# A change to a kernel

A Trainium2 kernel in Tile for eight cores. Each change is traced through the code before it is run; then its result is given, and at the end why.

## The inputs

From the reference program:

~~~python
D_MODEL = 1024
BATCH = 1
SEQ = 512
DEPTH = 2
N_MIXERS = 2
N_A = (DEPTH + 1) // 2
N_B = DEPTH // 2
D_FF = 2816
LRU_WIDTH = D_MODEL
LRU_HEADS = 16
LRU_HEAD_DIM = LRU_WIDTH // LRU_HEADS
LRU_C = 8.0
CONV_WIDTH = 4
SG_WIDTH = D_MODEL
SG_HEADS = 8
SG_HEAD_DIM = SG_WIDTH // SG_HEADS
CHUNK = 128
NORM_EPS = 1e-6
kernel_name = "hybrid_rglru_chunked_gmlp_macaron"
_drawn_inputs = setup_float32
def setup_float32(seed: int = 0) -> dict:
    key = jax.random.key(0)
    ks = jax.random.split(key, 32)
    f32 = jnp.float32
    def nrm(k, shape, fan_in):
        return jax.random.normal(k, shape, f32) * (fan_in ** -0.5)
    def gain(k, shape):
        return 1.0 + 0.05 * jax.random.normal(k, shape, f32)
    def small(k, shape):
        return 0.01 * jax.random.normal(k, shape, f32)
    x = jax.random.normal(ks[0], (BATCH, SEQ, D_MODEL), f32)
    a0 = jax.random.uniform(ks[14], (N_A, LRU_WIDTH), f32, 0.9, 0.999)
    p0 = a0 ** (1.0 / LRU_C)
    rec_lambda = jnp.log(p0) - jnp.log1p(-p0)
    return {
        "x": x,
        "ffn1_norm": gain(ks[1], (DEPTH, D_MODEL)),
        "ffn1_w_in": nrm(ks[2], (DEPTH, D_MODEL, 2 * D_FF), D_MODEL),
        "ffn1_w_out": nrm(ks[3], (DEPTH, D_FF, D_MODEL), D_FF),
        "mix_norm": gain(ks[4], (DEPTH, D_MODEL)),
        "ffn2_norm": gain(ks[5], (DEPTH, D_MODEL)),
        "ffn2_w_in": nrm(ks[6], (DEPTH, D_MODEL, 2 * D_FF), D_MODEL),
        "ffn2_w_out": nrm(ks[7], (DEPTH, D_FF, D_MODEL), D_FF),
        "rec_w_in": nrm(ks[8], (N_A, D_MODEL, 2 * LRU_WIDTH), D_MODEL),
        "rec_conv_w": nrm(ks[9], (N_A, CONV_WIDTH, LRU_WIDTH), CONV_WIDTH),
        "rec_conv_b": small(ks[10], (N_A, LRU_WIDTH)),
        "rec_gate_a_w": nrm(ks[11], (N_A, LRU_HEADS, LRU_HEAD_DIM, LRU_HEAD_DIM), LRU_HEAD_DIM),
        "rec_gate_a_b": small(ks[12], (N_A, LRU_HEADS, LRU_HEAD_DIM)),
        "rec_gate_x_w": nrm(ks[13], (N_A, LRU_HEADS, LRU_HEAD_DIM, LRU_HEAD_DIM), LRU_HEAD_DIM),
        "rec_gate_x_b": small(ks[15], (N_A, LRU_HEADS, LRU_HEAD_DIM)),
        "rec_lambda": rec_lambda,
        "rec_w_out": nrm(ks[16], (N_A, LRU_WIDTH, D_MODEL), LRU_WIDTH),
        "sg_w_in": nrm(ks[17], (N_B, D_MODEL, 2 * SG_WIDTH), D_MODEL),
        "sg_v_norm": gain(ks[18], (N_B, SG_WIDTH)),
        "sg_w_s": nrm(ks[19], (N_B, SG_HEADS, CHUNK, CHUNK), CHUNK),
        "sg_b_s": 1.0 + 0.1 * jax.random.normal(ks[20], (N_B, SG_HEADS, CHUNK), f32),
        "sg_w_out": nrm(ks[21], (N_B, SG_WIDTH, D_MODEL), SG_WIDTH),
        "final_norm": gain(ks[22], (D_MODEL,)),
    }
def setup_float32(seed=0):
    import zlib
    import numpy as np
    out = dict(_drawn_inputs(seed))
    spreads = {}
    factors = {'rec_gate_a_b': 48.25, 'rec_gate_x_b': 32.603, 'sg_v_norm': 3.62}
    for name, (base, spread) in spreads.items():
        noise = np.random.default_rng([zlib.crc32(name.encode()), seed]).standard_normal(out[name].shape)
        drawn = base * np.exp(spread * noise) if base else spread * noise
        out[name] = __import__('jax').numpy.asarray(drawn.astype(out[name].dtype))
    for name, factor in factors.items():
        out[name] = (out[name] * factor).astype(out[name].dtype)
    return out
def setup_inputs():
    return {k: jnp.asarray(v).astype(jnp.bfloat16) for k, v in setup_float32(0).items()}
~~~

## The kernel

This version passes the check below. Parts that the changes do not touch are left out, as marked.

~~~python
from concourse import mybir
import concourse.bass as bass
from concourse.masks import make_identity
BF = mybir.dt.bfloat16
F32 = mybir.dt.float32
I32 = mybir.dt.int32
ALU = mybir.AluOpType
ACTF = mybir.ActivationFunctionType
AX = mybir.AxisListType
NCH = 4
T = 128
D = 1024
KT = 8
FF = 352
EPS = 1e-6
NS = 6
MAGIC = 1597463007.0
GROUP = [list(range(8))]
ALL = ("core_a", "core_b", "hbm")
def input_shard_spec():
    return {
        "ffn1_w_out": (None, ALL, None),
        "ffn2_w_out": (None, ALL, None),
        "rec_conv_w": (None, None, ALL),
        "rec_conv_b": (None, ALL),
        "rec_gate_a_w": (None, ALL, None, None),
        "rec_gate_a_b": (None, ALL, None),
        "rec_gate_x_w": (None, ALL, None, None),
        "rec_gate_x_b": (None, ALL, None),
        "rec_lambda": (None, ALL),
        "rec_w_out": (None, ALL, None),
        "sg_v_norm": (None, ALL),
        "sg_w_s": (None, ALL, None, None),
        "sg_b_s": (None, ALL, None),
        "sg_w_out": (None, ALL, None),
    }
class Buf:
    def __init__(self, pool, tag, shape, dt, bufs):
        self.pool, self.tag, self.shape, self.dt, self.bufs = pool, tag, shape, dt, bufs
# ... lines 40 to 44 left out
class Op:
    __slots__ = ("eng", "dur", "fn", "deps", "lat", "key", "bufs", "end", "n", "succ", "ready", "idx", "tail")
class Plan:
    SAME = {"PE": 0.0, "ACT": 0.13, "DVE": 0.13, "POOL": 0.06, "SP": 0.0}
    def __init__(self):
        self.ops = []
    def op(self, eng, dur, fn, deps=(), bufs=(), lat=0.0, c=0, bonus=0.0):
        o = Op()
        o.eng, o.dur, o.fn, o.lat = eng, dur, fn, lat
        o.deps = [d for d in deps if d is not None]
        o.bufs = list(bufs)
        for b in o.bufs:
            b.users += 1
        o.key = bonus - 5.0 * c
        o.end = None
        o.succ = []
        o.idx = len(self.ops)
        self.ops.append(o)
        return o
    def _delay(self, a, b):
        if a.eng == b.eng and a.lat == 0.0:
            return self.SAME[a.eng]
        return 0.2 + a.lat
    def run(self):
        for o in self.ops:
            o.n = len(o.deps)
            o.ready = 0.0
            for d in o.deps:
                d.succ.append(o)
        for o in reversed(self.ops):
            o.tail = o.dur + max([self._delay(o, s) + s.tail for s in o.succ], default=0.0)
        cand = [o for o in self.ops if o.n == 0]
        free = {e: 0.0 for e in self.SAME}
        slots = {}
        left = {}
        releases = []
        now = 0.0
        done = 0
        events = []
        while done < len(self.ops):
            for r in [r for r in releases if r[0] <= now + 1e-9]:
                slots[r[1]] -= 1
                releases.remove(r)
            progressed = True
            while progressed:
                progressed = False
                for e in free:
                    if free[e] > now + 1e-9:
                        continue
                    best = None
                    for o in cand:
                        if o.eng != e or o.ready > now + 1e-9:
                            continue
                        need = {}
                        for b in o.bufs:
                            if not b.taken:
                                need[b.tag] = need.get(b.tag, 0) + 1
                        lim = {b.tag: b.bufs for b in o.bufs}
                        if any(slots.get(t, 0) + k > lim[t] for t, k in need.items()):
                            continue
                        if best is None or o.tail + o.key > best.tail + best.key:
                            best = o
                    if best is None:
                        continue
                    o = best
                    cand.remove(o)
                    for b in o.bufs:
                        if not b.taken:
                            b.taken = True
                            slots[b.tag] = slots.get(b.tag, 0) + 1
                            b.t = b.pool.tile(b.shape, b.dt, name=b.tag, tag=b.tag, bufs=b.bufs)
                            left[id(b)] = b.users
                    o.fn()
                    o.end = now + o.dur
                    free[e] = o.end
                    for b in o.bufs:
                        left[id(b)] -= 1
                        if left[id(b)] == 0:
                            releases.append((o.end + 0.2, b.tag))
                            events.append(o.end + 0.2)
                    events.append(o.end)
                    for s in o.succ:
                        s.n -= 1
                        t = o.end + self._delay(o, s)
                        s.ready = max(s.ready, t)
                        if s.n == 0:
                            cand.append(s)
                            events.append(s.ready)
                    done += 1
                    progressed = True
            later = [t for t in events if t > now + 1e-9]
            if not later:
                assert done == len(self.ops), "schedule stuck"
                break
            now = min(later)
            events = later
        return max(o.end + o.lat for o in self.ops)
# ... lines 142 to 168 stand in the diff
        win[key] = wp.tile([128, KT, 2, 384], BF, name=f"wi_{key}")
        wout[key] = wp.tile([128, 3, D], BF, name=f"wo_{key}")
    for key in ("rec", "sg"):
        mwin[key] = wp.tile([128, KT, 2, 128], BF, name=f"mwi_{key}")
        mwout[key] = wp.tile([128, D], BF, name=f"mwo_{key}")
# ... lines 174 to 242 stand in the diff
    dve.memset(epst[:], 0.0)
    hi = 1.02519989013671875e-3
    dve.memset(epst[0:1, :], hi)
    dve.memset(epst[32:33, :], EPS * D - hi)
    gw = wp.tile([128, 256], BF, name="gw")
    dve.memset(gw[:], 0.0)
    one1 = wp.tile([1, 128], BF, name="one1")
    dve.memset(one1[:], 1.0)
    rbuf = wp.tile([128, 3 + NCH * T], BF, name="rbuf")
    dve.memset(rbuf[:, 0:3], 0.0)
# ... lines 253 to 259 stand in the diff
    wsm = wp.tile([128, 128], BF, name="wsm")
    wsT = wp.tile([128, 128], BF, name="wsT")
    cdiag = wp.tile([128, 4, 128], BF, name="cdiag")
    adst = [[wp.tile([128, 8, 128], BF, name=f"ad{s}_{c}") for c in range(NCH)] for s in range(2)]
    gdst = [[wp.tile([128, 8, 128], BF, name=f"gd{s}_{c}") for c in range(NCH)] for s in range(2)]
    odst = [gdst[(NS - 1) % 2][c][:].rearrange("p r f -> p (r f)") for c in range(NCH)]
    sdst = [wp.tile([128, 8], F32, name=f"sd_{c}") for c in range(NCH)]
    def ad(s, c):
        return adst[s % 2][c]
# ... lines 269 to 287 stand in the diff
            cc.wait_inc(sem, inc, acquire=[dst_ap])
        def rsqrt(v, dep, p, n, c, bonus, vbufs):
            cost = 0.065 + n / 960.0
            y = B("rsy0" + str(n), [p, n], I32, 3)
            o = P.op("DVE", cost, lambda: dve.tensor_scalar(y[:], v().bitcast(I32), -0.5, MAGIC, ALU.mult, ALU.add),
                     [dep], [y] + vbufs, c=c, bonus=bonus)
            yap = lambda y=y: y[:].bitcast(F32)
            yb = y
            for it in range(2):
                t, t2, yn = (B(f"rs{q}{it}_{n}", [p, n], F32, 3) for q in "abc")
                o = P.op("DVE", cost, lambda t=t, yap=yap: dve.tensor_tensor(t[:], yap(), yap(), ALU.mult),
                         [o], [t, yb], c=c, bonus=bonus)
                o = P.op("DVE", cost, lambda t=t, t2=t2: dve.scalar_tensor_tensor(t2[:], t[:], -0.5, v(), ALU.mult, ALU.mult),
                         [o], [t, t2] + vbufs, c=c, bonus=bonus)
                o = P.op("DVE", cost, lambda t2=t2, yn=yn, yap=yap: dve.scalar_tensor_tensor(
                    yn[:], t2[:], 1.5, yap(), ALU.add, ALU.mult), [o], [t2, yn, yb], c=c, bonus=bonus)
                yb = yn
                yap = lambda yn=yn: yn[:]
            return yb, o
        wm = PB("y", [128, 512])
        P.op("PE", 3.5, lambda: [pe.matmul(wm[:], warm[:, 0:128], warm[:], start=True, stop=True) for _ in range(8)], [], [wm], bonus=1000)
        np1 = PB("m", [128, 16], BF)
        o = P.op("PE", 0.1, lambda: pe.transpose(np1[:], n1[:], ident[0:16, 0:16]), [], [np1], bonus=900)
# ... lines 311 to 362 stand in the diff
        osp = P.op("ACT", 2.8, rec_params, [p_ready])
        def rec_params2():
            dve.tensor_scalar(sp2[:], sp2[:], 2.0, None, ALU.mult)
            dve.tensor_scalar(hb[:, 0:1], col("ba"), 0.5, None, ALU.mult)
            dve.tensor_scalar(hb[:, 1:2], col("bx"), 0.5, None, ALU.mult)
            for i in range(2):
                for h in range(2):
                    dve.tensor_copy(gw[h * 64:(h + 1) * 64, i * 128 + h * 64:i * 128 + (h + 1) * 64],
                                    gwr[h * 64:(h + 1) * 64, i, :])
# ... lines 372 to 378 stand in the diff
        o = P.op("PE", 0.1, lambda: pe.transpose(wsp[:], wsm[:], ident[:]), [o], [wsp])
        def sgp():
            dve.tensor_copy(wsT[:], wsp[:])
# ... lines 382 to 389 stand in the diff
            evs = []
            for half in range(2):
                y = PB("y", [128, 4, 128])
                def mm(half=half, y=y):
                    for m in range(4):
                        mo = (half * 4 + m) * 128
                        for k in range(nk):
                            lhsT = w[:, k, mo:mo + 128] if nk > 1 else w[:, mo:mo + 128]
                            pe.matmul(y[:, m, :], lhsT, acts(k), start=(k == 0), stop=(k == nk - 1))
                o = P.op("PE", 4 * nk * 0.067, mm, [dep], [y, a], c=c)
                def ev(half=half, y=y):
                    yv = ysend[:].rearrange("p s (m t) -> p m s t", m=KT)
                    act_.activation(yv[:, half * 4:(half + 1) * 4], y[:].rearrange("p m (s t) -> p m s t", s=8),
                                    ACTF.Copy, scale=scale)
                evs.append(P.op("ACT", 0.48, ev, [o], [y, ysend], c=c, bonus=2))
            return P.op("POOL", 0.1, lambda: send(ysend[:], ad(s, c)[:], rearrange="R p S f -> S p R f"),
                        evs, [ysend], lat=1.5, c=c, bonus=20)
        def in_proj(s, c, deps, w, gu, m, ps, sl):
            def mm():
                for k in range(KT):
                    pe.matmul(sl(ps), w[:, k, gu, m * 128:(m + 1) * 128], rhs(s, c, k), start=(k == 0), stop=(k == KT - 1))
            return P.op("PE", KT * 0.067, mm, deps, [ps], c=c)
        def ffn(s, c, key, scale, deps):
            w = win[key]
            g = PB("g", [128, 3, 128])
            u = PB("u", [128, 3, 128])
            og = [in_proj(s, c, deps, w, 0, m, g, lambda ps, m=m: ps[:, m, :]) for m in range(3)]
            ou = [in_proj(s, c, deps + og, w, 1, m, u, lambda ps, m=m: ps[:, m, :]) for m in range(3)]
            sg = B("sgt", [128, 3, 128], F32, 2)
            a = B("act", [128, 3, 128], BF, 2)
            o = P.op("ACT", 0.4, lambda: act_.activation(sg[:], g[:], ACTF.Silu), og, [g, sg], c=c)
            o = P.op("DVE", 0.47, lambda: dve.tensor_tensor(a[:], sg[:], u[:], ALU.mult), [o] + ou, [sg, u, a], c=c, bonus=2)
            return out_proj(s, c, o, a, lambda k: a[:, k, :], wout[key], 3, scale)
        def gelu2(ps, sl, dep, nm, odt, c):
            x2, z, z2, th = (B(nm + q, [128, T]) for q in ("x2", "z", "z2", "th"))
            g2 = B(nm + "g2", [128, T], odt)
            o = P.op("ACT", 0.16, lambda: act_.activation(x2[:], sl(ps), ACTF.Square), [dep], [ps, x2], c=c)
            o = P.op("ACT", 0.2, lambda: act_.activation(z[:], x2[:], ACTF.Copy, scale=0.044715, bias=1.0), [o], [x2, z], c=c)
            o = P.op("DVE", 0.2, lambda: dve.tensor_tensor(z2[:], z[:], sl(ps), ALU.mult), [o], [z, z2, ps], c=c)
            o = P.op("ACT", 0.2, lambda: act_.activation(th[:], z2[:], ACTF.Tanh, scale=0.7978845608028654), [o], [z2, th], c=c)
            o = P.op("DVE", 0.2, lambda: dve.scalar_tensor_tensor(g2[:], th[:], 1.0, sl(ps), ALU.add, ALU.mult), [o], [th, ps, g2], c=c)
            return g2, o
        scan_dep = [None]
        def rec(s, c, deps):
            w = mwin["rec"]
            ps = PB("g", [128, 2, 128])
            opr = in_proj(s, c, deps, w, 1, 0, ps, lambda p: p[:, 1, :])
            opy = in_proj(s, c, deps + [opr], w, 0, 0, ps, lambda p: p[:, 0, :])
            off = 3 + c * T
            o = P.op("ACT", 0.16, lambda: act_.activation(rbuf[:, off:off + T], ps[:, 1, :], ACTF.Copy), [opr], [ps], c=c)
            gp = PB("u", [128, 3, 128])
            def conv():
                for j in range(4):
                    b = off - 3 + j
                    pe.matmul(gp[:, 2, :], cdiag[:, j, :], rbuf[:, b:b + T], start=(j == 0), stop=(j == 3))
            o = P.op("PE", 0.27, conv, [o, rec_ready], [gp], c=c, bonus=5)
            rcb = B("rcb", [128, T], BF)
            orc = P.op("ACT", 0.16, lambda: act_.activation(rcb[:], gp[:, 2, :], ACTF.Identity, bias=col("conv_b")), [o], [gp, rcb], c=c)
            def gates():
                for i in range(2):
                    pe.matmul(gp[:, i, :], gw[:, i * 128:(i + 1) * 128], rcb[:], start=True, stop=True)
            ogt = P.op("PE", 0.14, gates, [orc], [gp, rcb], c=c, bonus=5)
            ta, tx, tp, tpc, r1a, r1, av, y0, tx1, m1 = (B(q, [128, T]) for q in ("ta", "tx", "tp", "tpc", "r1a", "r1", "av", "qy0", "tx1", "m1"))
            o = P.op("ACT", 0.16, lambda: act_.activation(ta[:], gp[:, 0, :], ACTF.Tanh, bias=hb[:, 0:1], scale=0.5), [ogt], [gp, ta], c=c, bonus=2)
            otp = P.op("ACT", 0.2, lambda: act_.activation(tp[:], ta[:], ACTF.Tanh, bias=sp2[:], scale=sp2[:]), [o], [ta, tp], c=c, bonus=2)
            otx = P.op("ACT", 0.16, lambda: act_.activation(tx[:], gp[:, 1, :], ACTF.Tanh, bias=hb[:, 1:2], scale=0.5), [ogt], [gp, tx], c=c)
            o = P.op("POOL", 0.27, lambda: pool.tensor_scalar(tx1[:], tx[:], 1.0, None, ALU.add), [otx], [tx, tx1], c=c)
            om1 = P.op("POOL", 0.4, lambda: pool.tensor_tensor(m1[:], tx1[:], rcb[:], ALU.mult), [o], [tx1, m1, rcb], c=c)
            otc = P.op("DVE", 0.14, lambda: dve.tensor_scalar(tpc[:], tp[:], 0.0, None, ALU.max), [otp], [tp, tpc], c=c)
            o = P.op("DVE", 0.14, lambda: dve.tensor_scalar(r1a[:], tpc[:], 1.0, None, ALU.add), [otc], [tpc, r1a], c=c)
            or1 = P.op("DVE", 0.2, lambda: dve.reciprocal(r1[:], r1a[:]), [o], [r1a, r1], c=c)
            oav = P.op("POOL", 0.27, lambda: pool.tensor_scalar(av[:], r1[:], 2.0, -1.0, ALU.mult, ALU.add), [or1], [r1, av], c=c)
            om2 = P.op("DVE", 0.2, lambda: dve.tensor_tensor(m1[:], m1[:], r1[:], ALU.mult), [or1, om1], [r1, m1], c=c)
            y, oy = rsqrt(lambda: tpc[:], otc, 128, T, c, 0, [tpc])
            w1 = B("w1", [128, T])
            bx = B("bx", [128, T])
            o = P.op("DVE", 0.2, lambda: dve.tensor_tensor(w1[:], tpc[:], y[:], ALU.mult), [oy], [tpc, y, w1], c=c)
            o = P.op("DVE", 0.2, lambda: dve.tensor_tensor(bx[:], m1[:], w1[:], ALU.mult), [o, om2], [m1, w1, bx], c=c)
            osc = P.op("DVE", 0.3, lambda: dve.tensor_tensor_scan(
                hscan[c][:], av[:], bx[:], 0.0 if c == 0 else hscan[c - 1][:, T - 1:T], ALU.mult, ALU.add),
                [o, oav, scan_dep[0]], [av, bx], c=c)
            scan_dep[0] = osc
            g2, og = gelu2(ps, lambda p: p[:, 0, :], opy, "ry", F32, c)
            a = B("ract", [128, T], BF)
            o = P.op("DVE", 0.2, lambda: dve.scalar_tensor_tensor(a[:], g2[:], 0.5, hscan[c][:], ALU.mult, ALU.mult), [osc, og], [g2, a], c=c)
            return out_proj(s, c, o, a, lambda k: a[:], mwout["rec"], 1, 1.0)
        def sgm(s, c, deps):
            w = mwin["sg"]
            ps = PB("g", [128, 2, 128])
            opv = in_proj(s, c, deps, w, 1, 0, ps, lambda p: p[:, 1, :])
            opu = in_proj(s, c, deps + [opv], w, 0, 0, ps, lambda p: p[:, 0, :])
            vt, ov = gelu2(ps, lambda p: p[:, 1, :], opv, "sv", BF, c)
            v2 = PB("u", [128, 128], BF)
            ot = P.op("PE", 0.1, lambda: pe.transpose(v2[:], vt[:], ident[:]), [ov], [vt, v2], c=c, bonus=5)
            junk, st, ms = B("sjunk", [128, T]), B("st", [128, 1]), B("sms", [128, 1])
            o = P.op("ACT", 0.2, lambda: act_.activation(junk[:], v2[:], ACTF.Square, scale=0.5 / 32.0, accum_out=st[:]), [ot], [v2, junk, st], c=c)
            o = P.op("POOL", 0.1, lambda: send(st[:], sdst[c][:], repeat="R p f -> S p (R f)"), [o], [st], lat=1.3, c=c, bonus=20)
            u2, ou = gelu2(ps, lambda p: p[:, 0, :], opu, "ry", F32, c)
            o = P.op("DVE", 0.1, lambda: dve.tensor_reduce(ms[:], sdst[c][:], AX.X, ALU.add), [o], [ms], c=c)
            ms2 = B("sms2", [128, 1])
            o = P.op("DVE", 0.07, lambda: dve.tensor_scalar(ms2[:], ms[:], EPS, None, ALU.add), [o], [ms, ms2], c=c)
            rstd, o = rsqrt(lambda: ms2[:], o, 128, 1, c, 0, [ms2])
            vn = B("svn", [128, T], BF)
            o = P.op("DVE", 0.2, lambda: dve.scalar_tensor_tensor(vn[:], v2[:], rstd[:], gvh[:], ALU.mult, ALU.mult), [o, sg_ready], [v2, rstd, vn], c=c)
            sps = PB("m", [128, 128])
            def spat():
                pe.matmul(sps[:], one1[:], bs[:], start=True, stop=False)
                pe.matmul(sps[:], vn[:], wsT[:], start=False, stop=True)
            o = P.op("PE", 0.15, spat, [o], [sps, vn], c=c, bonus=5)
            a = B("ract", [128, T], BF)
            o = P.op("DVE", 0.2, lambda: dve.scalar_tensor_tensor(a[:], u2[:], 0.5, sps[:], ALU.mult, ALU.mult), [o, ou], [u2, sps, a], c=c)
            return out_proj(s, c, o, a, lambda k: a[:], mwout["sg"], 1, 1.0)
        def owner(s, c, gname, gl, dep):
            bn = 8
            d = ad(s, c)
            t1, t2, t3 = B("t1", [128, 4, 128], BF), B("t2", [128, 2, 128]), B("t3", [128, 128])
            h = hown[c]
            o = P.op("DVE", 0.335, lambda: dve.tensor_tensor(t1[:], d[:, 0:4], d[:, 4:8], ALU.add), [dep], [t1], c=c, bonus=bn)
            o = P.op("DVE", 0.335, lambda: dve.tensor_tensor(t2[:], t1[:, 0:2], t1[:, 2:4], ALU.add), [o], [t1, t2], c=c, bonus=bn)
# ... lines 509 to 520 stand in the diff
            def nmm():
                pe.matmul(nps[:], ones[:], epst[:], start=True, stop=False)
                for k in range(KT):
                    pe.matmul(nps[:], ones[:], sq[:, k, :], start=False, stop=(k == KT - 1))
            o = P.op("PE", 0.3, nmm, [osq], [nps, sq], c=c, bonus=bn + 10)
            rstd, o = rsqrt(lambda: nps[:], o, 128, 16, c, bn, [nps])
            hn = B("hnsend", [128, KT, 16], BF, 3)
            o = P.op("DVE", 0.2, lambda: dve.tensor_tensor(
                hn[:], hg[:], rstd[:].unsqueeze(1).broadcast_to([128, KT, 16]), ALU.mult), [o, ohg], [hn, hg, rstd], c=c, bonus=bn)
            return P.op("POOL", 0.1, lambda: send(hn[:].rearrange("p k t -> p (k t)"), gd(s, c)[:], repeat="R p f -> S p R f"),
                        [o], [hn], lat=1.5, c=c, bonus=20)
        def final(c, sq, osq, hg, ohg):
            bn = 8
            nps = PB("m", [16, 1])
            def nmm():
                pe.matmul(nps[:], epst[:], ones[:, 0:1], start=True, stop=False)
                for k in range(KT):
                    pe.matmul(nps[:], sq[:, k, :], ones[:, 0:1], start=False, stop=(k == KT - 1))
            o = P.op("PE", 0.3, nmm, [osq], [nps, sq], c=c, bonus=bn + 10)
            rstd, o = rsqrt(lambda: nps[:], o, 16, 1, c, bn, [nps])
            op = PB("m", [16, D], BF)
            def tr():
                for k in range(KT):
                    pe.transpose(op[:, k * 128:(k + 1) * 128], hg[:, k, :], ident[:])
            ot = P.op("PE", 0.55, tr, [ohg], [op, hg], c=c, bonus=bn + 10)
            ob = B("ob", [16, D], BF)
            oa = P.op("DVE", 0.55, lambda: dve.tensor_scalar(ob[:, 0:512], op[:, 0:512], rstd[:], None, ALU.mult), [o, ot], [op, ob, rstd], c=c, bonus=bn)
# ... lines 548 to 557 stand in the diff
            o = ffn(2, c, "f20", 0.5, [o, wl["f20"]])
            o = owner(2, c, "ffn1_norm", 1, o)
            o = ffn(3, c, "f11", 0.5, [o, wl["f11"]])
            o = owner(3, c, "mix_norm", 1, o)
            o = sgm(4, c, [o, wl["sg"]])
# ... lines 563 to 566 stand in the diff
~~~

## The check

Each version is built for the chip and then run in the instruction-level simulator with its race detector on. The run must end, and the outputs must be finite and agree with the reference within bounds. A version can fail by a data race, a semaphore race, a deadlock, NaN or inf, wrong values, a read of memory that it has not written, or a refusal by the build. The simulator fills memory that was never written with NaN and refuses most reads of bytes that still belong to an earlier tile. Tile gives a tile its slot at its first write; tiles of one tag take their slots in the order in which the code first writes them, while other ready work may be reordered; a deadlock over slots is found when the kernel is built. The race detector takes semaphore waits and drains, with what follows from them, as order. Queue order serves between TensorE's matmuls and transposes, except in the row-tile case below; on another engine it does not order a compute instruction's write after an earlier compute instruction's read, whatever the distance. It also counts as data races, when nothing orders them, two engines on one PSUM bank and 32-partition quadrant, reads included; two matmuls from different row tiles of one tiling mode into one bank and quadrant; and two Pool instructions in which different Q7 cores both read or both write the same 16 partitions, the cores being counted from each operand's start partition. A wait on an engine's compute instruction covers its earlier compute instructions. Most reads of SBUF or PSUM bytes last written under another tensor's name are refused, padding included.

## Change 1, to the kernel above

~~~diff
--- before.py
+++ after.py
@@ -142,27 +142,31 @@
 def kernel(tc, ins, outs):
     nc = tc.nc
     out = outs[0]
-    pid = nc.partition_id()
+    pid = nc.sync.partition_id()
+    pid_act = nc.scalar.partition_id()
     with (
         tc.sbuf_pool(name="wt", bufs=1) as wp,
         tc.sbuf_pool(name="wk", bufs=1) as wk,
         tc.psum_pool(name="ps", bufs=1) as pp,
         tc.manual_schedule(),
     ):
-        build(tc, nc, ins, out, pid, wp, wk, pp)
-def build(tc, nc, ins, out, pid, wp, wk, pp):
+        build(tc, nc, ins, out, pid, pid_act, wp, wk, pp)
+def build(tc, nc, ins, out, pid, pid_act, wp, wk, pp):
     act_, dve, pe, pool, sp = nc.scalar, nc.vector, nc.tensor, nc.gpsimd, nc.sync
-    xs = [wp.tile([128, D], BF, name=f"x{c}") for c in range(NCH)]
-    hn0 = [wp.tile([128, KT, T], BF, name=f"hn0_{c}") for c in range(NCH)]
+    x0 = wp.tile([128, D], BF, name="x0")
+    hn0 = wp.tile([128, KT, T], BF, name="hn0")
     n1 = wp.tile([16, 128], BF, name="n1")
-    pr = wp.tile([56, 128], BF, name="pr")
+    prA = wp.tile([24, 128], BF, name="prA")
+    prB = wp.tile([24, 128], BF, name="prB")
     xown = wp.tile([64, D], BF, name="xown")
     warm = wp.tile([128, 512], BF, name="warm")
     dummy = wp.tile([128, 1], F32, name="dummy")
     dve.memset(warm[:], 0.0)
     dve.memset(dummy[:], 0.0)
-    sp.dma_start(out=xs[0][:], in_=ins["x"][0, 0:T, :])
+    sp.dma_start(out=x0[:], in_=ins["x"][0, 0:T, :])
     act_.dma_start(out=n1[:], in_=ins["ffn1_norm"].rearrange("l (k p) -> (l k) p", p=128))
+    for c in range(NCH):
+        act_.dma_start(out=xown[c * 16:(c + 1) * 16, :], in_=ins["x"][0, bass.ds(pid_act * 16 + c * T, 16), :])
     act_.activation(dummy[:], dummy[:], ACTF.Silu)
     win, wout, mwin, mwout = {}, {}, {}, {}
     for key in ("f10", "f20", "f11", "f21"):
@@ -174,69 +178,47 @@
     ident = wp.tile([128, 128], BF, name="ident")
     make_identity(nc, ident[:])
     for key in ("f10", "f20", "f11", "f21"):
-        e = dve if key == "f10" else pool
-        e.memset(win[key][:, :, :, FF:384], 0.0)
-        e.memset(wout[key][96:128, 2, :], 0.0)
-    def load_in(key, wi, l, gu, hh):
+        dve.memset(win[key][:, :, :, FF:384], 0.0)
+    paced = []
+    def load(out, in_, pace=True):
+        d = sp.dma_start(out=out, in_=in_)
+        if pace:
+            if len(paced) >= 2:
+                tc.add_manual_dep(d.ins, paced[-2].ins.name, mybir.DependencyInfo(
+                    mybir.DependencyClass.Sync, mybir.DependencyReason.DATA), reason="pace")
+            paced.append(d)
+    def load_in(key, wi, l, gu, hh, pace=True):
         src = wi[l].rearrange("(k p) f -> p k f", p=128)
-        sp.dma_start(
-            out=win[key][:, hh * 4:(hh + 1) * 4, gu, 0:FF],
-            in_=src[:, hh * 4:(hh + 1) * 4, bass.ds(pid * FF + gu * 2816, FF)],
-        )
-    def load_out(key, wo, l):
-        sp.dma_start(out=wout[key][:, 0:2, :], in_=wo[l, 0:256, :].rearrange("(k p) d -> p k d", p=128))
-        sp.dma_start(out=wout[key][0:96, 2, :], in_=wo[l, 256:352, :])
+        load(win[key][:, hh * 4:(hh + 1) * 4, gu, 0:FF],
+             src[:, hh * 4:(hh + 1) * 4, bass.ds(pid * FF + gu * 2816, FF)], pace)
+    def load_out(key, wo, l, pace=True):
+        load(wout[key][:, 0:2, :], wo[l, 0:256, :].rearrange("(k p) d -> p k d", p=128), pace)
+        load(wout[key][0:96, 2, :], wo[l, 256:352, :], pace)
     def load_mix(key, wi, wo):
         src = wi[0].rearrange("(k p) f -> p k f", p=128)
         for gu in range(2):
-            sp.dma_start(out=mwin[key][:, :, gu, :], in_=src[:, :, bass.ds(pid * 128 + gu * 1024, 128)])
-        sp.dma_start(out=mwout[key][:], in_=wo[0])
-    def load_ffn(key, wi, wo, l):
+            load(mwin[key][:, :, gu, :], src[:, :, bass.ds(pid * 128 + gu * 1024, 128)])
+        load(mwout[key][:], wo[0])
+    def load_ffn(key, wi, wo, l, pace=True):
         for gu in range(2):
             for hh in range(2):
-                load_in(key, wi, l, gu, hh)
-        load_out(key, wo, l)
+                load_in(key, wi, l, gu, hh, pace)
+        load_out(key, wo, l, pace)
     w1i, w1o, w2i, w2o = ins["ffn1_w_in"], ins["ffn1_w_out"], ins["ffn2_w_in"], ins["ffn2_w_out"]
-    for gu in range(2):
-        for hh in range(2):
-            load_in("f10", w1i, 0, gu, hh)
-    sp.dma_start(out=xs[1][:], in_=ins["x"][0, T:2 * T, :])
-    load_out("f10", w1o, 0)
-    for c in range(2, NCH):
-        sp.dma_start(out=xs[c][:], in_=ins["x"][0, c * T:(c + 1) * T, :])
+    load_ffn("f10", w1i, w1o, 0, False)
     load_mix("rec", ins["rec_w_in"], ins["rec_w_out"])
+    load(prB[0:16, :], ins["ffn2_norm"].rearrange("l (k p) -> (l k) p", p=128))
+    load(prB[16:24, :], ins["final_norm"].rearrange("(k p) -> k p", p=128))
     load_ffn("f20", w2i, w2o, 0)
     load_ffn("f11", w1i, w1o, 1)
     load_mix("sg", ins["sg_w_in"], ins["sg_w_out"])
-    load_ffn("f21", w2i, w2o, 1)
-    for c in range(NCH):
-        pool.dma_start(out=xown[c * 16:(c + 1) * 16, :], in_=ins["x"][0, bass.ds(pid * 16 + c * T, 16), :])
-    NROW = {}
-    row = 0
-    for nm, src in (
-        ("mix_norm", ins["mix_norm"].rearrange("l (k p) -> (l k) p", p=128)),
-        ("ffn2_norm", ins["ffn2_norm"].rearrange("l (k p) -> (l k) p", p=128)),
-        ("final_norm", ins["final_norm"].rearrange("(k p) -> k p", p=128)),
-        ("conv_w", ins["rec_conv_w"][0]),
-        ("conv_b", ins["rec_conv_b"][:, :]),
-        ("lam", ins["rec_lambda"][:, :]),
-        ("ba", ins["rec_gate_a_b"].rearrange("o h d -> o (h d)")),
-        ("bx", ins["rec_gate_x_b"].rearrange("o h d -> o (h d)")),
-    ):
-        n = src.shape[0]
-        act_.dma_start(out=pr[row:row + n, :], in_=src)
-        NROW[nm] = row
-        row += n
-    nrow = row
-    gwr = wp.tile([128, 2, 64], BF, name="gwr")
-    for i, nm in enumerate(("rec_gate_a_w", "rec_gate_x_w")):
-        pool.dma_start(out=gwr[:, i, :], in_=ins[nm][0].rearrange("h i j -> (h i) j"))
     wsraw = wp.tile([128, 128], BF, name="wsraw")
     bs = wp.tile([1, 128], BF, name="bs")
     gv = wp.tile([128, 128], BF, name="gv")
-    sp.dma_start(out=wsraw[:], in_=ins["sg_w_s"][0, 0])
-    sp.dma_start(out=bs[:], in_=ins["sg_b_s"][0])
-    sp.dma_start(out=gv[:], in_=ins["sg_v_norm"][0:1, :].broadcast_to([128, 128]))
+    load(wsraw[:], ins["sg_w_s"][0, 0])
+    load(bs[:], ins["sg_b_s"][0])
+    load(gv[:], ins["sg_v_norm"][0:1, :].broadcast_to([128, 128]))
+    load_ffn("f21", w2i, w2o, 1)
     ones = wp.tile([128, 128], BF, name="ones")
     dve.memset(ones[:], 1.0 / D)
     epst = wp.tile([128, 16], BF, name="epst")
@@ -253,7 +235,8 @@
     hscan = [wp.tile([128, T], F32, name=f"hs{c}") for c in range(NCH)]
     hown = [wp.tile([128, KT, 16], F32, name=f"h{c}") for c in range(NCH)]
     n1t = wp.tile([128, 16], F32, name="n1t")
-    pt = wp.tile([128, 56], F32, name="pt")
+    pta = wp.tile([128, 24], F32, name="pta")
+    ptb = wp.tile([128, 24], F32, name="ptb")
     sp2 = wp.tile([128, 1], F32, name="sp2")
     hb = wp.tile([128, 2], F32, name="hb")
     gvh = wp.tile([128, 128], F32, name="gvh")
@@ -269,19 +252,36 @@
     def gd(s, c):
         return gdst[s % 2][c]
     shared = [t[:] for ts in adst + gdst + [sdst] for t in ts]
-    with tc.collective(replica_groups=GROUP, shared_outs=shared, sems=2 * NS * NCH + NCH) as cc:
+    with tc.collective(replica_groups=GROUP, shared_outs=shared, sems=2 * NS * NCH + 2 * NCH) as cc:
         sems = list(cc.sems)
+        NROW = {"ffn1_norm": (n1t, 0), "ffn2_norm": (ptb, 0), "final_norm": (ptb, 16)}
+        row = 0
+        for nm, src in (
+            ("mix_norm", ins["mix_norm"].rearrange("l (k p) -> (l k) p", p=128)),
+            ("conv_w", ins["rec_conv_w"][0]),
+            ("conv_b", ins["rec_conv_b"][:, :]),
+            ("lam", ins["rec_lambda"][:, :]),
+            ("ba", ins["rec_gate_a_b"].rearrange("o h d -> o (h d)")),
+            ("bx", ins["rec_gate_x_b"].rearrange("o h d -> o (h d)")),
+        ):
+            n = src.shape[0]
+            pool.dma_start(out=prA[row:row + n, :], in_=src)
+            NROW[nm] = (pta, row)
+            row += n
+        gwr = wp.tile([128, 2, 64], BF, name="gwr")
+        for i, nm in enumerate(("rec_gate_a_w", "rec_gate_x_w")):
+            pool.dma_start(out=gwr[:, i, :], in_=ins[nm][0].rearrange("h i j -> (h i) j"))
         P = Plan()
         def B(tag, shape, dt=F32, bufs=2):
             return Buf(wk, tag, shape, dt, bufs)
         def PB(tag, shape, dt=F32, bufs=2):
             return Buf(pp, tag, shape, dt, bufs)
         def col(nm, i=0):
-            r = NROW[nm] + i
-            return pt[:, r:r + 1]
+            t, r = NROW[nm]
+            return t[:, r + i:r + i + 1]
         def cols8(nm, l=0):
-            t, r = (n1t, 8 * l) if nm == "ffn1_norm" else (pt, NROW[nm] + 8 * l)
-            return t[:, r:r + 8]
+            t, r = NROW[nm]
+            return t[:, r + 8 * l:r + 8 * l + 8]
         def send(src_ap, dst_ap, **kw):
             sem = sems.pop()
             inc = cc.remote_dma_broadcast_einops(dst_ap, src_ap, remote_sem=sem, **kw)
@@ -311,52 +311,50 @@
         ops_n1 = P.op("DVE", 0.1, lambda: dve.tensor_copy(n1t[:], np1[:]), [o], [np1], bonus=900)
         def load_op(t):
             return P.op("SP", 0.0, lambda: None, [], lat=t, bonus=1000)
+        ld = load_op(3.2)
+        junk = B("junk0", [128, D], BF, 1)
+        ss, v = B("ss0", [128, 1], F32, 1), B("v0", [128, 1], F32, 1)
+        dg = B("dg", [128, 128], BF, 1)
+        bn = 50
+        o = P.op("ACT", 0.95, lambda: act_.activation(
+            junk[:], x0[:], ACTF.Square, scale=1.0 / 32.0, accum_out=ss[:]), [ld], [junk, ss], bonus=bn)
+        o = P.op("DVE", 0.07, lambda: dve.tensor_scalar(v[:], ss[:], EPS, None, ALU.add), [o], [ss, v], bonus=bn)
+        rs, o = rsqrt(lambda: v[:], o, 128, 1, 0, bn, [v])
+        o = P.op("DVE", 0.2, lambda: dve.tensor_scalar(dg[:], ident[:], rs[:], None, ALU.mult), [o], [dg, rs], bonus=bn)
         hn_ready = []
-        for c in range(NCH):
-            ld = load_op([3.2, 8.0, 10.0, 10.8][c])
-            junk = B("junk0", [128, D], BF, 1)
-            ss = B("ss0", [128, 1], F32, 2)
-            v = B("v0", [128, 1], F32, 2)
-            dg = B("dg", [128, 128], BF, 2)
-            bonus = 20
-            o = P.op("ACT", 0.95, lambda c=c, junk=junk, ss=ss: act_.activation(
-                junk[:], xs[c][:], ACTF.Square, scale=1.0 / 32.0, accum_out=ss[:]), [ld], [junk, ss], c=c, bonus=bonus)
-            o = P.op("DVE", 0.07, lambda ss=ss, v=v: dve.tensor_scalar(v[:], ss[:], EPS, None, ALU.add), [o], [ss, v], c=c, bonus=bonus)
-            rs, o = rsqrt(lambda v=v: v[:], o, 128, 1, c, bonus, [v])
-            o = P.op("DVE", 0.2, lambda dg=dg, rs=rs: dve.tensor_scalar(dg[:], ident[:], rs[:], None, ALU.mult), [o], [dg, rs], c=c, bonus=bonus)
-            done = []
-            for half in range(2):
-                xp = PB("y", [128, 4, 128])
-                def mm(xp=xp, half=half, c=c, dg=dg):
+        for half in range(2):
+            xp = PB("y", [128, 4, 128])
+            def mm(xp=xp, half=half):
+                for k in range(4):
+                    kk = half * 4 + k
+                    pe.matmul(xp[:, k, :], x0[:, kk * 128:(kk + 1) * 128], dg[:], start=True, stop=True)
+            om = P.op("PE", 0.3, mm, [o], [xp, dg], bonus=bn)
+            if half == 0:
+                oe = P.op("DVE", 0.6, lambda xp=xp: dve.tensor_tensor(
+                    hn0[:, 0:4, :], xp[:], n1t[:, 0:4].unsqueeze(2).broadcast_to([128, 4, 128]), ALU.mult),
+                    [om, ops_n1], [xp], bonus=bn)
+            else:
+                def ev(xp=xp):
                     for k in range(4):
-                        kk = half * 4 + k
-                        pe.matmul(xp[:, k, :], xs[c][:, kk * 128:(kk + 1) * 128], dg[:], start=True, stop=True)
-                om = P.op("PE", 0.3, mm, [o], [xp, dg], c=c, bonus=bonus)
-                if half == 0:
-                    oe = P.op("DVE", 0.6, lambda xp=xp, c=c: dve.tensor_tensor(
-                        hn0[c][:, 0:4, :], xp[:], n1t[:, 0:4].unsqueeze(2).broadcast_to([128, 4, 128]), ALU.mult),
-                        [om, ops_n1], [xp], c=c, bonus=bonus)
-                else:
-                    def ev(xp=xp, c=c):
-                        for k in range(4):
-                            act_.activation(hn0[c][:, 4 + k, :], xp[:, k, :], ACTF.Copy, scale=n1t[:, 4 + k:5 + k])
-                    oe = P.op("ACT", 0.65, ev, [om, ops_n1], [xp], c=c, bonus=bonus)
-                done.append(oe)
-            hn_ready.append(done)
-        ld = load_op(6.0)
+                        act_.activation(hn0[:, 4 + k, :], xp[:, k, :], ACTF.Copy, scale=n1t[:, 4 + k:5 + k])
+                oe = P.op("ACT", 0.65, ev, [om, ops_n1], [xp], bonus=bn)
+            hn_ready.append(oe)
+        ld = load_op(4.2)
         xo = PB("m", [128, KT, 64], BF)
         def xot():
             for k in range(KT):
                 pe.transpose(xo[:, k, :], xown[:, k * 128:(k + 1) * 128], ident[0:64, 0:64])
-        o = P.op("PE", 0.5, xot, [ld], [xo], bonus=0)
+        o = P.op("PE", 0.5, xot, [ld], [xo], bonus=30)
         res_ready = [
-            P.op("DVE", 0.2, lambda c=c: dve.tensor_copy(hown[c][:], xo[:, :, c * 16:(c + 1) * 16]), [o], [xo], bonus=0)
+            P.op("DVE", 0.2, lambda c=c: dve.tensor_copy(hown[c][:], xo[:, :, c * 16:(c + 1) * 16]), [o], [xo], bonus=30, c=(c - 1) % 4)
             for c in range(NCH)
         ]
-        ld = load_op(9.0)
-        prp = PB("m", [128, 56], BF)
-        o = P.op("PE", 0.1, lambda: pe.transpose(prp[:, 0:nrow], pr[0:nrow, :], ident[0:nrow, 0:nrow]), [ld], [prp], bonus=10)
-        p_ready = P.op("DVE", 0.12, lambda: dve.tensor_copy(pt[:, 0:nrow], prp[:, 0:nrow]), [o], [prp], bonus=10)
+        def params(raw, dst, n, t):
+            prp = PB("m", [128, 24], BF)
+            o = P.op("PE", 0.1, lambda: pe.transpose(prp[:, 0:n], raw[0:n, :], ident[0:n, 0:n]), [load_op(t)], [prp], bonus=10)
+            return P.op("DVE", 0.12, lambda: dve.tensor_copy(dst[:, 0:n], prp[:, 0:n]), [o], [prp], bonus=10)
+        p_ready = params(prA, pta, row, 9.0)
+        pB_ready = params(prB, ptb, 24, 18.0)
         def rec_params():
             act_.activation(sp2[:], col("lam"), ACTF.Softplus, scale=-1.0)
             act_.activation(dummy[:], dummy[:], ACTF.Silu)
@@ -372,7 +370,7 @@
             for j in range(4):
                 dve.tensor_scalar(cdiag[:, j, :], ident[:], col("conv_w", j), None, ALU.mult)
         rec_ready = P.op("DVE", 1.5, rec_params2, [osp])
-        ld = load_op(40.0)
+        ld = load_op(43.0)
         o = P.op("POOL", 0.4, lambda: pool.affine_select(
             out=wsm[:], in_=wsraw[:], pattern=[[-1, 128]], compare_op=ALU.is_ge, fill=0.0, base=0, channel_multiplier=1), [ld])
         wsp = PB("m", [128, 128], BF)
@@ -382,8 +380,8 @@
             dve.tensor_scalar(gvh[:], gv[:], 0.5, None, ALU.mult)
         sg_ready = P.op("DVE", 0.4, sgp, [o], [wsp])
         def rhs(s, c, k):
-            if s == 0:
-                return hn0[c][:, k, :]
+            if s == 0 and c == 0:
+                return hn0[:, k, :]
             return gd(s - 1, c)[:].rearrange("p r (k t) -> p k r t", k=KT)[:, k]
         def out_proj(s, c, dep, a, acts, w, nk, scale):
             ysend = B("ysend", [128, 8, 128], BF, 3)
@@ -509,12 +507,17 @@
             o = P.op("DVE", 0.2, lambda: dve.tensor_tensor(t3[:], t2[:, 0], t2[:, 1], ALU.add), [o], [t2, t3], c=c, bonus=bn)
             hf = h[:].rearrange("p k t -> p (k t)")
             oh = P.op("DVE", 0.2, lambda: dve.tensor_tensor(hf, hf, t3[:], ALU.add), [o, res_ready[c]], [t3], c=c, bonus=bn)
+            return norm(s, c, gname, gl, oh)
+        def norm(s, c, gname, gl, oh):
+            bn = 8
+            h = hown[c]
             sq = B("hsq", [128, KT, 16], BF)
             osq = P.op("ACT", 0.2, lambda: act_.activation(sq[:], h[:], ACTF.Square), [oh], [sq], c=c, bonus=bn)
             last = s == NS - 1
             hg = B("hgl" if last else "hg", [128, KT, 16], BF if last else F32)
+            gready = {"ffn1_norm": ops_n1, "mix_norm": p_ready}.get(gname, pB_ready)
             ohg = P.op("POOL", 0.41, lambda: pool.tensor_tensor(
-                hg[:], h[:], cols8(gname, gl).unsqueeze(2).broadcast_to([128, KT, 16]), ALU.mult), [oh, p_ready], [hg], c=c, bonus=bn)
+                hg[:], h[:], cols8(gname, gl).unsqueeze(2).broadcast_to([128, KT, 16]), ALU.mult), [oh, gready], [hg], c=c, bonus=bn)
             if last:
                 return final(c, sq, osq, hg, ohg)
             nps = PB("m", [128, 16])
@@ -548,10 +551,11 @@
             oc = P.op("ACT", 0.5, lambda: act_.activation(ob[:, 512:D], op[:, 512:D], ACTF.Copy, scale=rstd[:]), [o, ot], [op, ob, rstd], c=c, bonus=bn)
             o = P.op("POOL", 0.1, lambda: send(ob[:], odst[c], repeat="R t d -> S (R t) d"), [oa, oc], [ob], lat=1.5, c=c, bonus=20)
             return P.op("SP", 0.5, lambda: sp.dma_start(out=out[0, c * T:(c + 1) * T, :], in_=odst[c]), [o], lat=2.0, c=c)
-        wload = {"f10": 7.0, "rec": 13.0, "f20": 19.0, "f11": 25.0, "sg": 28.0, "f21": 34.0}
+        wload = {"f10": 7.0, "rec": 16.0, "f20": 26.0, "f11": 36.0, "sg": 42.0, "f21": 55.0}
         wl = {k: load_op(v) for k, v in wload.items()}
         for c in range(NCH):
-            o = ffn(0, c, "f10", 0.5, hn_ready[c] + [wl["f10"]])
+            o = hn_ready if c == 0 else [norm(-1, c, "ffn1_norm", 0, res_ready[c])]
+            o = ffn(0, c, "f10", 0.5, o + [wl["f10"]])
             o = owner(0, c, "mix_norm", 0, o)
             o = rec(1, c, [o, wl["rec"]])
             o = owner(1, c, "ffn2_norm", 0, o)
@@ -563,4 +567,4 @@
             o = owner(4, c, "ffn2_norm", 1, o)
             o = ffn(5, c, "f21", 0.5, [o, wl["f21"]])
             owner(5, c, "final_norm", 0, o)
-        P.run()
+        print("makespan", P.run())
~~~

### Trace

1. The diff, hunk by hunk.
 - `kernel`/`build`: `pid` now comes from `nc.sync`, and `pid_act` from `nc.scalar`. `xs[4]` becomes `x0`, and the four `hn0` tiles become one. `pr[56]` becomes `prA[24]` and `prB[24]`. The `xown` loads move to the ACT queue.
 - Weights: the pad memsets change engine and one line goes. A paced `load` helper wraps the SP DMAs. Load order changes, `f21` moves after `wsraw`, `bs` and `gv`, and the old parameter block and `gwr` loads go.
 - `pt` splits into `pta` and `ptb`, both [128, 24] F32.
 - Collective: the semaphore count rises from `2*NS*NCH + NCH` to `2*NS*NCH + 2*NCH`. The `prA` and `gwr` loads move inside on the Pool queue. `NROW` now holds (tile, row), and `col` and `cols8` follow.
 - First norm: only chunk 0 goes through `x0`, `dg` and `hn0`. `params` runs twice on PSUM tag "m".
 - A load time moves from 40.0 to 43.0.
 - `rhs`: `hn0` is read only for s = 0, c = 0.
 - `owner` is split, and `norm` gets its own `gready`.
 - Stage 0 for c = 1..3 uses `norm(-1, c, "ffn1_norm", 0, ...)`. `P.run()` is printed.

2. Registers. `pid` is used in `load_in` and `load_mix`, both issued by `sp.dma_start`. `pid_act` is used only in `act_.dma_start(out=xown[...])`. Each register expression therefore stays on the engine that holds it, and the old Pool use of `pid` is gone. No remaining printed line uses it on another engine.

3. Parameter rows. Is any column of `pta` or `ptb` unwritten or misnumbered? The `prA` rows are mix_norm 0..15, conv_w 16..19, conv_b 20, lam 21, ba 22, bx 23, so `row` ends at 24, the height of the tile. The `prB` rows are ffn2_norm 0..15 and final_norm 16..23. `params(prA, pta, row, 9.0)` and `params(prB, ptb, 24, 18.0)` transpose and copy all 24. `cols8("ffn2_norm", 1)` reads columns 8..15 and `cols8("final_norm", 0)` reads 16..23. `cols8("ffn1_norm", 0)` reads `n1t` 0..7. This closes on `dve.tensor_copy(dst[:, 0:n], prp[:, 0:n])` with n = 24.

4. Gain dependencies in the plan. `gready` is `ops_n1` for ffn1_norm, `p_ready` for mix_norm and `pB_ready` otherwise. Each matches the tile read, so the emitted order puts the write ahead of the read.

5. Semaphores. Sends to `ad`: 6 stages x 4 chunks = 24. Sends to `gd` from stages 0..4: 20, plus 4 final sends to `odst`, plus 4 to `sdst`: 52, the old count 2*6*4 + 4. The new `norm(-1, c)` runs for c = 1, 2, 3, so 55 pops. The allocation is 48 + 8 = 56, so `sems.pop()` never meets an empty list and one semaphore stays unused.

6. The slot of `gd(-1, c)`. `gdst[s % 2]` with s = -1 gives `gdst[1]`, and `rhs(0, c, k)` reads `gd(s - 1, c)`, the same tile. The next writer of `gdst[1][c]` is `norm(1, c)`. Can a peer send that while this core still reads for `ffn(0, c)`? A peer's `norm(1, c)` needs `ad(1, c)` from every core. This core sends that after `rec(1, c)`, which follows `owner(0, c)`, which needs this core's own `ffn(0, c)` output. The dependency chain closes it. `odst` also lives in `gdst[1]`.

7. Pacing. `load` gives each paced DMA an edge naming `paced[-2]`, two earlier on SP: the third paced load waits for the first, the fourth for the second, and so on to the last of `f21`. If the edge makes the later DMA wait, it points backwards in queue order and no cycle forms. The printed lines do not settle the direction beyond the reason "pace" and the instruction passed first; the use fits the later one waiting.

8. Weight padding. Before the change each key had two memsets, `e.memset(win[key][:, :, :, FF:384], 0.0)` and `e.memset(wout[key][96:128, 2, :], 0.0)`. Afterwards the loop holds only `dve.memset(win[key][:, :, :, FF:384], 0.0)`. Who now writes partitions 96..127 of `wout[key][:, 2, :]`? `load_out` writes `wout[key][:, 0:2, :]`, which is k = 0 and 1 on all partitions. It then writes `wout[key][0:96, 2, :]` from rows 256..351, which is 96 rows. 128 + 128 + 96 = 352 = FF, so there is no more data to load. The stretch of the file around the removed line stands in the diff, and no other printed line writes `wout`.

9. Is that region read? `ffn` calls `out_proj(s, c, o, a, lambda k: a[:, k, :], wout[key], 3, scale)`, so nk = 3. For half 0, m = 0, mo = 0, the k loop uses `lhsT = w[:, k, mo:mo + 128]`. At k = 2 that is `wout["f10"][:, 2, 0:128]` on all 128 partitions, and `acts(2)` is `a[:, 2, :]`, also 128. The contraction is not cut to 96. A middle trip (half 0, m = 3) reads columns 384..511, and the last (half 1, m = 3) reads 896..1023; each takes partitions 96..127 again.

10. Could zero activations hide it? The `win` columns 352..383 are still zeroed, so rows 96..127 of `g` and `u` at m = 2 are 0, and silu(0) * 0 = 0 in `a`. The unwritten weights are NaN in the simulator, and 0 x NaN is NaN. A matmul computes `lhsT.T @ rhs`, as the Trainium skill states in "TensorE: Matmul & The Clock Gate", so every output row m sums over all 128 partitions and the whole of `y` would be NaN. The read itself is of bytes that nothing wrote, in a tile of its own in a `bufs=1` pool.

11. Remaining places. The PSUM tags y, g, u and m stay at two slots each, 8 banks, and the smaller `prp` adds none. SBUF shrinks by three `x` tiles and three `hn0` tiles. The `xown` writes cover partitions 0..63 in four 16-row pieces before `xot`. `n1t` is ready before the `hn0` evacuations through `ops_n1`. `hn0[:, 0:4]` is written on DVE and 4..7 on ACT before `rhs(0, 0, k)`, since both ops are in `hn_ready`.

12. Weighing. One fault is certain on every schedule and every core: partitions 96..127 of `wout[...][:, 2, :]` are read at the first `out_proj`, for chunk 0 of stage 0, before any exchange. Its consequence is NaN in `y` and then in `ysend`, so NaN is the second name for it. The first event is a read of memory never written, caused by the dropped memset. Steps 2 to 7 and 11 left no earlier fault. The forecast is failure by an unwritten read.

Verdict before the run: it reads memory that it has not written, or goes out of bounds (chance of passing: 4 in 100).

### Result

The version read memory that it had not written, or went out of bounds.

~~~text
concourse.bass_interp.WorkerFailure: Worker process crashed during simulation: 1 (exit code 1), 3 (exit code 1), 4 (exit code 1), 5 (exit code 1), 6 (exit code 1), 7 (exit code 1)
Worker 1 raised RuntimeError: Attempt to read data for sbuf tensor wo_f10_127 (id: 15) accessed memory that's partially uninitialized
(The other workers' errors are in this exception's `raised`, and on stderr.)
~~~

## Trying a fix

Steps 8 to 10 found this fault. The message's `wo_f10_127` is `wout["f10"]`, and its unwritten part is partitions 96 to 127 of plane k = 2, whose memset the change dropped. The same slip holds for f20, f11 and f21, so the memset returns in the loop over all four keys.

~~~diff
--- before.py
+++ after.py
@@ -180,4 +180,5 @@
     for key in ("f10", "f20", "f11", "f21"):
         dve.memset(win[key][:, :, :, FF:384], 0.0)
+        dve.memset(wout[key][96:128, 2, :], 0.0)
     paced = []
     def load(out, in_, pace=True):
~~~

The restored line writes rows 96 to 127 of plane 2 for all four keys, and `load_out` fills the other 352 rows, so each `out_proj` reads only written bytes. The memset and the loads touch disjoint partitions, and no tile or semaphore is added. The remaining risk is a second fault that the early stop hid: the 55 pops against 56 semaphores, the reuse of `gdst[1]` by `norm(-1, c)`, or the pacing edges. Chance of passing: 85 in 100.

The patched version passed the check.

The run confirms that the restored `dve.memset` closes the read; it was not run on a chip. The patch cures the fault and gives up only the dropped line: the memsets stay on DVE, and pacing, gain split and load order remain. One phrase of the forecast is false, "touch disjoint partitions": `wout[key][:, 0:2, :]` is loaded on all 128 partitions, so it shares 96 to 127 with the memset; only the bytes are disjoint.

## Why change 1 failed

The rule comes from the stated check: a matmul may not read memory that was never written, whatever value the other operand holds. Before the change `e.memset(wout[key][96:128, 2, :], 0.0)` met it, since `out_proj` takes all 128 partitions of the third slab.

On a chip those bytes would be whatever SBUF held. With finite leftovers the zero activations cancel them; a leftover NaN or infinity would spread through the sum over 128 rows. The code allows that harm, though no run on a chip shows it (not run).

The trace in hindsight. The forecast was right, and steps 8 and 9 decided it. One phrase goes too far: step 12 puts the read "before any exchange". The sends of `norm(-1, c)` for c = 1..3 wait on `res_ready[c]` and the norm, not on chunk 0's `out_proj`, so they may come first; what holds is that chunk 0's own path to that read needs no exchange. The forecast does not rest on it. Step 1's "the pad memsets change engine" holds for f20, f11 and f21 only: with `e = dve if key == "f10" else pool`, f10's were on DVE already. Recounted: 128 + 128 + 96 = 352; `prA` rows 16 + 4 + 1 + 1 + 1 + 1 = 24; semaphores 24 + 20 + 4 + 4 = 52, plus 3 is 55, of 56 allocated. Step 7 left the direction of the pacing edge open, resting partly on its `reason="pace"`; the patched version keeps those lines, so its pass settles that they do not deadlock. It also keeps the gain split and the tile reuse in `gdst[1]`, and the check found no fault in them. Step 10's NaN did not appear, because the read was refused first, as step 12 ranked it.

To carry over. When a change removes a memset that pads a weight tile, check that every matmul slice over that tile is cut to the loaded partitions, or that something else writes the rest before the read; zeros in the other operand do not make the unwritten rows readable.
